# A change to a kernel

A Trainium2 kernel in Tile. Each change is traced through the code before it is run; then its result is given, and at the end why.

## The inputs

From the reference program:

~~~python
D_MODEL = 1024
BATCH = 1
SEQ = 512
DEPTH = 1
N_META = 16
EPS = 1e-6
NEG_INF = -1e30
MLA_HEADS = 16
Q_RANK = 256
KV_RANK = 128
NOPE_DIM = 64
ROPE_DIM = 32
V_DIM = 64
ROPE_THETA = 10000.0
Q_BLOCK = 128
SSM_HEADS = 16
SSM_HEAD_DIM = 64
D_INNER = SSM_HEADS * SSM_HEAD_DIM
SSM_GROUPS = 2
HEADS_PER_GROUP = SSM_HEADS // SSM_GROUPS
D_STATE = 64
CONV_WIDTH = 4
CONV_DIM = D_INNER + 2 * SSM_GROUPS * D_STATE
CHUNK = 128
N_EXPERT_GROUPS = 4
EXPERTS_PER_GROUP = 8
N_EXPERTS = N_EXPERT_GROUPS * EXPERTS_PER_GROUP
TOP_K = 2
D_EXPERT = 256
PROJ_SIZES = (Q_RANK, KV_RANK, ROPE_DIM, D_INNER, CONV_DIM, SSM_HEADS, D_MODEL, D_MODEL)
D_IN_PROJ = Q_RANK + KV_RANK + ROPE_DIM + D_INNER + CONV_DIM + SSM_HEADS + 2 * D_MODEL
kernel_name = "hybrid_mla_ssd_gated_hmoe"
~~~

The reference program's inputs, by name, type and shape:

~~~text
x: float32 [1, 512, 1024]
meta_tokens: float32 [16, 1024]
norm_mix: float32 [1, 1024]
w_in: float32 [1, 1024, 4784]
mla_q_norm: float32 [1, 256]
mla_w_uq: float32 [1, 256, 1536]
mla_kv_norm: float32 [1, 128]
mla_w_ukv: float32 [1, 128, 2048]
ssm_conv_w: float32 [1, 4, 1280]
ssm_conv_b: float32 [1, 1280]
ssm_dt_bias: float32 [1, 16]
ssm_a_log: float32 [1, 16]
ssm_d_skip: float32 [1, 16]
ssm_norm: float32 [1, 1024]
w_branch_attn: float32 [1, 1024, 1024]
w_branch_ssm: float32 [1, 1024, 1024]
w_out: float32 [1, 1024, 1024]
norm_ffn: float32 [1, 1024]
moe_w_group: float32 [1, 1024, 4]
moe_b_group: float32 [1, 4]
moe_w_expert: float32 [1, 1024, 32]
moe_b_expert: float32 [1, 32]
moe_w_gate: float32 [1, 32, 1024, 256]
moe_w_up: float32 [1, 32, 1024, 256]
moe_w_down: float32 [1, 32, 256, 1024]
norm_final: float32 [1024]
~~~

## The kernel

This version passes the check below. Parts that the changes do not touch are left out, as marked.

~~~python
from contextlib import ExitStack, contextmanager
import numpy as np
import concourse.bass as bass
import concourse.tile as tile
from concourse import mybir
from concourse._compat import with_exitstack
F32 = mybir.dt.float32
F32R = mybir.dt.float32r
BF16 = mybir.dt.bfloat16
I32 = mybir.dt.int32
U32 = mybir.dt.uint32
AF = mybir.ActivationFunctionType
ALU = mybir.AluOpType
AX = mybir.AxisListType
PSUM = bass.MemoryType.PSUM
T = 512
NM = 16
L = T + NM
D = 1024
KD = 8
H = 16
NE = 32
# ... lines 23 to 30 left out
NR_ = 8
# ... lines 32 to 42 left out
CAP = 64
GCAP = 256
# ... lines 45 to 52 left out
CST = {}
# ... lines 54 to 56 left out
    CST[_n] = (_o, _o + _w)
    _o += _w
NCST = _o
# ... lines 60 to 62 left out
def hybrid_layer(ctx: ExitStack, tc, A, out):
    nc = tc.nc
    act, dve, pool, pe = nc.scalar, nc.vector, nc.gpsimd, nc.tensor
    cp = ctx.enter_context(tc.tile_pool(name="cp", bufs=1))
    sm = ctx.enter_context(tc.tile_pool(name="sm", bufs=2))
    big = ctx.enter_context(tc.tile_pool(name="big", bufs=1))
    front = ctx.enter_context(ExitStack())
    gr = front.enter_context(tc.tile_pool(name="gr", bufs=NR_))
    gp = front.enter_context(tc.tile_pool(name="gp", bufs=NG))
# ... lines 72 to 78 left out
    psp = ctx.enter_context(tc.tile_pool(name="psp", bufs=8, space=PSUM))
    drp = ctx.enter_context(tc.tile_pool(name="drp", bufs=1, space=bass.MemoryType.DRAM))
    @contextmanager
    def in_order(*engines):
# ... lines 83 to 86 left out
        for i in traced[n:]:
            if any(i.engine == e.engine for e in engines):
                k = str(i.engine)
                if k in prev:
                    tc.add_manual_dep(i, prev[k], mybir.DependencyInfo(mybir.DependencyClass.NoSync,
                                                                       mybir.DependencyReason.DATA), reason="in_order")
                prev[k] = i.name
    def ps(name):
        return psp.tile([128, 512], F32, tag="ps", name=name)
# ... lines 96 to 100 left out
    def gt(name, dt=F32, n=L, p=gp):
        return p.tile([128, GW], dt, tag="g", name=name)[:, :n]
    def glist(name, cnt, dt=F32, n=L, p=gp):
        return [gt(f"{name}{i}", dt, n, p) for i in range(cnt)]
    pv = cp.tile([128, NPV], F32, name="pv")
    cst = cp.tile([128, NCST], F32, name="cst")
# ... lines 107 to 114 left out
    ident, tri, mask_s, ones = (cs(n) for n in ("ident", "tri", "mask_s", "ones"))
    mhalf = cp.tile([128, 4], F32, name="mhalf")
    dve.memset(mhalf, -0.5)
    one1 = cp.tile([1, 4], F32, name="one1")
    dve.memset(one1, 1.0)
    act.activation(one1[0:1, 0:1], one1[0:1, 0:1], AF.Square)
# ... lines 121 to 125 left out
    nc.scalar.dma_start(cst[:, :128], A["cst"][:, :128])
    for hh in range(2):
# ... lines 128 to 137 left out
    ic = cs("ic")
    trib, onesb = cp.tile([128, 128], BF16, name="trib"), cp.tile([128, 128], BF16, name="onesb")
    identb, maskb = cp.tile([128, 128], BF16, name="identb"), cp.tile([128, 128], BF16, name="maskb")
    def rstd_small(dst, ssum, n, p=128, w=1):
        t = sm.tile([128, 4], F32, tag="rs", name="rs", bufs=4)
        dve.tensor_scalar(t[:p, :w], ssum, 1.0 / n, EPS, op0=ALU.mult, op1=ALU.add)
        pool.tensor_tensor(dst, t[:p, :w], mhalf[:p, :w], op=ALU.pow)
    def split_into(h, l, src):
        act.activation(h, src, AF.Copy)
        dve.tensor_sub(l, src, h.bitcast(F32))
    uh, ul = btile("uh", F32R), btile("ul", F32R)
    ssq = sm.tile([128, 16], F32, tag="ssq", name="ssq", bufs=1)
    rst = sm.tile([128, 8], F32, tag="rst", name="rst", bufs=1)
    def u_rstd(i):
        p = 128 if i < 4 else NM
        junk = gq.tile([128, 2 * GW], BF16, tag="g", name="junk")[:p, :D]
        if i < 4:
            act.activation(junk, xin[:, i], AF.Square, accum_out=ssq[:, i:i + 1])
        else:
            for hh in range(2):
                act.activation(junk[:, :T], xt[i][hh][:p], AF.Square, accum_out=ssq[:p, i + hh:i + hh + 1])
            dve.tensor_add(ssq[:p, i:i + 1], ssq[:p, i:i + 1], ssq[:p, i + 1:i + 2])
        rstd_small(rst[:p, i:i + 1], ssq[:p, i:i + 1], D, p)
# ... lines 161 to 167 left out
    def u_turn(i, hh):
# ... lines 169 to 171 left out
        if (i, hh) in gained:
            act.activation(xx, xx, AF.Copy, scale=r)
# ... lines 174 to 176 left out
        for k in range(4):
            pe.transpose(pt[:, k], xx[:, k * 128:(k + 1) * 128], ident[:p, :p])
# ... lines 179 to 188 left out
    def split_w(src, name, k, eng=dve):
# ... lines 190 to 193 left out
        act.activation(r[0], src, AF.Copy)
# ... lines 195 to 224 left out
    def rms_feat(srcs, rngs, n, tag, nf=(0, 0)):
        sqs = []
        for kk, parts in enumerate(srcs):
            sq = gt("sq" + tag)
            for p_, (n0, n1) in zip(parts, rngs):
                act.activation(sq[:, n0:n1], p_, AF.Square)
# ... lines 231 to 240 left out
        pp, pb = ps("rs" + tag), [ps("rb" + tag) for _ in range((len(blocks) + 3) // 4)]
        for b, (t0, t1) in enumerate(blocks):
            for kk, sq in enumerate(sqs):
                pe.matmul(pp[:t1 - t0, b:b + 1], sq[:, t0:t1], ones[:, 0:1], start=(kk == 0), stop=(kk == len(sqs) - 1),
                          skip_group_check=True)
        m, rs = (sm.tile([128, 8], F32, tag="rf" + x, name="rf" + x, bufs=2) for x in "ms")
        full = sum(t1 - t0 == 128 for t0, t1 in blocks)
        for c0, c1, p in ((0, full, 128), (full, len(blocks), NM)):
            if c1 > c0:
                dve.tensor_scalar(m[:p, c0:c1], pp[:p, c0:c1], 1.0 / n, EPS, op0=ALU.mult, op1=ALU.add)
                pool.tensor_tensor(rs[:p, c0:c1], m[:p, c0:c1], mhalf[:p, :c1 - c0], op=ALU.pow)
        if nf[1]:
            filler(nf[1])
        r = gt("rinv" + tag)
        for b, (t0, t1) in enumerate(blocks):
            p = t1 - t0
            pe.matmul(pb[b // 4][:, (b % 4) * 128:(b % 4) * 128 + p], rs[:p, b:b + 1].to_broadcast([p, 128]),
                      ident[:p, :p], start=True, stop=True)
        for i, x in enumerate(pb):
            t0 = n0 + i * 512
            act.activation(r[:, t0:min(t0 + 512, n1)], x[:, :min(512, n1 - t0)], AF.Copy)
# ... lines 262 to 268 left out
    with in_order(act, dve, pool, pe, nc.sync):
# ... lines 270 to 296 left out
        nc.sync.dma_start(cst[:, 128:], A["cst"][:, 128:])
# ... lines 298 to 310 left out
    for d_, s_ in ((trib, cs("before")), (onesb, ones), (identb, ident), (maskb, mask_s)):
# ... lines 312 to 314 left out
    cwh = cp.tile([128, 50], F32, name="cwh")
    tc.keep_in_program_order(dve.tensor_scalar(cwh, pv[:, cw0:cw0 + 50], 0.5, None, op0=ALU.mult))
    xs = btile("xs", tag="v")
    bT = gt("bT")
    cd = glist("cd", 2, n=T)
    def conv_tile(j):
        pj = first[1] if j == 8 else proj_full(3 + j if j < 8 else j - 7, f"xbc{j}")
        xp = gt("xp", n=3 + L)
        acc = gt("cacc")
        pool.memset(xp[:, :3], 0.0)
        for p_, (n0, n1) in zip(pj, HALF):
            act.activation(xp[:, 3 + n0:3 + n1], p_, AF.Copy)
        act.activation(acc, xp[:, 3:], AF.Identity, scale=cwh[:, j * 4 + 3:j * 4 + 4], bias=cwh[:, 40 + j:41 + j])
# ... lines 328 to 342 left out
    dtr, krp = gt("dtr"), gt("krp")
    rope_k = gt("rope_k")
# ... lines 345 to 348 left out
    kro = gt("kro")
# ... lines 350 to 353 left out
    id16 = cst[64:80, CST["ident"][0] + 64:CST["ident"][0] + 80]
# ... lines 355 to 365 left out
    act.activation(aa, aa, AF.Exp, scale=-1.0)
# ... lines 367 to 380 left out
    dve.scalar_tensor_tensor(av, dtT, -1.0, nA[:, None, :].to_broadcast([128, 5, H]), op0=ALU.mult, op1=ALU.mult)
# ... lines 382 to 384 left out
    pe.matmul(pac[:, :64], tri, av[:, :4].rearrange("p c h -> p (c h)"), start=True, stop=True)
    pe.matmul(pac[:, 64:128], ones, av[:, :4].rearrange("p c h -> p (c h)"), start=True, stop=True)
    pe.matmul(pac[:NM, 128:144], tri[:NM, :NM], av[:NM, 4], start=True, stop=True)
# ... lines 388 to 398 left out
    pe.transpose(pat[:64, :128], acs[:, :4].rearrange("p c h -> p (c h)"), ident)
# ... lines 400 to 406 left out
    def latent_kv(_):
        p_ckv = proj_full(11, "ckv")
        r = rms_feat([p_ckv], HALF, 128, "kv", (1, 1))
        ckvn = gt("ckvn")
# ... lines 411 to 413 left out
    def latent_q(k):
        lat[k] = proj_x(12 + k, f"cq{k}")
        if k:
            r = rms_feat([[lat[0]], [lat[1]]], [(0, T)], 256, "q", (1, 1))
            for k in range(2):
                cqn = gt("cqn", n=T)
                dve.scalar_tensor_tensor(cqn, lat[k], pvs("g_q", k), r[:, :T], op0=ALU.mult, op1=ALU.mult)
                split_into(cqh[k], cql[k], cqn)
    ckh, ckl = gt("ckh", F32R), gt("ckl", F32R)
# ... lines 423 to 427 left out
    def gate_z(j):
        pz = proj_x(14 + j, f"z{j}")
        tz = gt("tz", n=T, p=gr)
        act.activation(tz, pz, AF.Tanh, scale=0.5)
        dve.scalar_tensor_tensor(tz, tz, 1.0, pz, op0=ALU.add, op1=ALU.mult)
        sz.append(tz)
    def gate_attn(j):
        pg = proj_x(30 + j, f"ga{j}")
        act.activation(ga[j], pg, AF.Tanh, scale=0.5)
    sg = []
    def gate_ssm(j):
        pg = proj_x(22 + j, f"gs{j}")
        sg.append(gt("sg", n=T))
        return act.activation(sg[j], pg, AF.Tanh, scale=0.5)
# ... lines 442 to 447 left out
    def ssd_a(c):
# ... lines 449 to 464 left out
        for hh in range(2):
            px = ps("px")
            for j in range(4):
                pe.transpose(px[:n, j * 128:(j + 1) * 128], xs[:, hh * 4 + j, t0:t0 + n], ident)
            hs = slice(hh * 8, hh * 8 + 8)
            xv = xdt[hh][:n].rearrange("s j (e p) -> s (j e) p", e=2)
            dve.tensor_mul(xv, px[:n].rearrange("s (e p) -> s e p", p=64),
                           dtT[:n, c, hs][:, :, None].to_broadcast([n, 8, 64]))
            if c != 3:
                pool.tensor_tensor(xdd[hh][:n].rearrange("s j (e p) -> s (j e) p", e=2), xv,
                                   dec[:n, c, hs][:, :, None].to_broadcast([n, 8, 64]), op=ALU.mult)
        if c != 3:
            pb = ps("pb")
            pe.transpose(pb[:n, :128], bT[:, t0:t0 + n], ident)
            act.activation(bdup[:n], pb[:n, :128].rearrange("s (g n) -> s g n", g=2)[:, :, None, :]
                           .to_broadcast([n, 2, 2, 64]), AF.Copy)
        if c != 4:
            eal = sx.tile([128, 2, 4], F32, tag="eal", name="eal", bufs=2)
            for g in range(2):
                act.activation(ce[g], ce[g], AF.Exp)
                dve.tensor_copy(eal[:, g], ce[g][:, :, 127])
                pool.tensor_tensor(ce[g], ce[g], cd[g][:, c * 128:(c + 1) * 128][:, None, :].to_broadcast([128, 4, 128]),
                                   op=ALU.mult)
            cbm = sx.tile([128, 2, 128], F32, tag="cbm", name="cbm", bufs=2)
            for g in range(2):
# ... lines 490 to 492 left out
                dve.tensor_mul(cbm[:, g], pcb[:, :128], tri)
            for i in range(4):
# ... lines 495 to 498 left out
                dve.tensor_mul(lm[i], lm[i], cbm[:, i // 2][:, None, :].to_broadcast([128, 4, 128]))
        st_[c] = n, t0, xdt, xdd, bdup, lm, ce, eal
    def ssd_b(c):
        n, t0, xdt, xdd, bdup, lm, ce, eal = st_.pop(c)
        prev, nxt = bd[c % 2], bd[0 if c == 4 else (c + 1) % 2]
        if c not in (3, 4):
            for g in range(2):
                for e in range(2):
                    r0 = slice(e * 64, (e + 1) * 64)
                    pool.tensor_tensor(nxt[g][r0, :, r0], prev[g][r0, :, r0],
                                       eal[r0, g][:, :, None].to_broadcast([64, 4, 64]), op=ALU.mult)
# ... lines 510 to 522 left out
        if c != 4:
            for g in range(2):
                py = ps("py")
                for j4 in range(4):
                    o = py[:, j4 * 128:(j4 + 1) * 128]
                    pe.matmul(o, prev[g][:, j4], ce[g][:, j4], start=True, stop=False, skip_group_check=True)
                    for e in range(2):
                        pe.matmul(o[e * 64:(e + 1) * 64], xdt[g][:, j4, e * 64:(e + 1) * 64],
                                  lm[2 * g + j4 // 2][:, 2 * (j4 % 2) + e], start=False, stop=True, skip_group_check=True)
# ... lines 532 to 537 left out
    def filler(n):
        for _ in range(min(n, len(fill))):
# ... lines 540 to 552 left out
    yh, yl = btile("yh", F32R, T, tag="v"), glist("yl", 8, F32R, T, gr)
# ... lines 554 to 596 left out
    wk_ = [(gt("wkh", F32R, T), gt("wkl", F32R, T)) for _ in range(2)]
    with in_order(act, dve):
        kvh, kvl = split_w(wkv[:, D:], "wv", 2)
        for i in range(2):
            split_into(*wk_[i], wkv[:, i * 512:(i + 1) * 512])
        for b in range(5):
            n = 128 if b < 4 else NM
            t0 = b * 128
            for hh in range(2):
                pvv = ps("pvv")
                mm3(pvv[:n], [((ckh[:, t0:t0 + n], ckl[:, t0:t0 + n]), (kvh[:, hh], kvl[:, hh]))])
                act.activation(vt[:, b, hh * 512:(hh + 1) * 512] if b < 4 else vm[hh][:NM], pvv[:n], AF.Copy)
    oh = btile("oh", F32R, T, tag="v")
    oh = [oh[:, j] for j in range(8)]
    ol = glist("ol", 8, F32R, T, gr)
    amask, rq_c, rq_s = gt("amask", p=gq), gt("rq_c", n=T, p=gq), gt("rq_s", n=T, p=gq)
# ... lines 613 to 618 left out
    ones_row = ones[96:97, 0:1].to_broadcast([1, L])
    for kh_, kl_ in ksets:
        split_into(kh_[64:96], kl_[64:96], kro[64:96])
        act.activation(kh_[96:97], ones_row, AF.Copy)
# ... lines 623 to 636 left out
    def q_weights(c, i):
        r = glist("wqs", 2, F32R, T, gr if c and i else gp)
# ... lines 639 to 644 left out
    def rope(n):
# ... lines 646 to 648 left out
        if i == 0:
            pr = ps("pr")
            q_mm(pr, rotw[g4 // 2], (g4 % 2) * 128)
            ra, rb = used[:2] if g4 > 1 else [gt("ra", n=T, p=p) for p in ((gr, gr) if g4 else (gq, gl_))]
            act.activation(ra, pr, AF.Copy)
# ... lines 654 to 662 left out
    def rope_split(g4):
        if g4 in rot:
            parts = [gt("rs", F32R, T, p) for p in ((gr, gr) if g4 else (gl_, gp))]
            split_into(*parts, rot[g4])
            rot[g4] = parts
    def prep(j):
# ... lines 669 to 675 left out
        for e in range(2):
# ... lines 677 to 680 left out
            for p_, (n0, n1) in zip(pk, ((0, 264), (264, 528))):
                act.activation(kh_[0:64, n0:n1], p_[r0, :264], AF.Copy)
                dve.tensor_sub(kl_[0:64, n0:n1], p_[r0, :264], kh_[0:64, n0:n1].bitcast(F32))
            act.activation(qh_[0:64], pq[r0], AF.Copy, scale=qscale)
# ... lines 685 to 690 left out
    def find_max(h):
        kh_, qh_ = ksets[h % 4][0], qsets[h % 4][0]
        mx = mxs[h] = sm.tile([128, 8], F32, tag="mx", name="mx", bufs=3)
        for parts in ([(0, 0, 144), (1, 0, 272), (3, 0, 16)], [(2, 0, 400)], [(3, 16, 528)]):
            sp, c0 = ps("sp"), 0
            for i, n0, n1 in parts:
                pe.matmul(sp[:, c0:c0 + n1 - n0], qh_[0:96, i * 128:(i + 1) * 128], kh_[0:96, n0:n1], start=True, stop=True,
                          skip_group_check=True)
                c0 += n1 - n0
            c0 = 0
            for i, n0, n1 in parts:
# ... lines 702 to 704 left out
                dve.tensor_tensor_reduce(s_, s_, amask[:, L - nk + n0:L - nk + n1], 1.0, -3.0e38,
                                         op0=ALU.add, op1=ALU.max, accum_out=mx[:, n_:n_ + 1])
                c0 += n1 - n0
        dve.tensor_tensor(mx[:, 3:4], mx[:, 3:4], mx[:, 4:5], op=ALU.max)
    def put_max(h):
        qh_, mx = qsets[h % 4][0], mxs.pop(h)
        pmr = ps("pmr")
        pe.transpose(pmr[:4, :128], mx[:, :4], ident)
        mn = sx.tile([4, 128], F32R, tag="mn", name="mn", bufs=2)
        act.activation(mn, pmr[:4, :128], AF.Copy, scale=-1.0)
        last_mn[0] = nc.scalar.dma_start(qh_[96:97].bitcast(F32).rearrange("o (i n) -> o i n", i=4), mn.bitcast(F32))
    def probs(h, h1=None):
# ... lines 717 to 720 left out
        for parts in ([0], [1], [2, 3, 4]):
            if h1 is not None and parts[0] == HP:
                put_max(h1)
            st, pb = ps("st"), (pw[:, :512], pw[:, 512:], None)[parts[0]] if parts[0] < 2 else gt("pb", n=T)
# ... lines 725 to 744 left out
    def p_times_v(j, PP, eng=pool, mid=None):
        po = ps("po")
        for b in range(5):
            if b == MB and mid:
                mid()
            for e, P in enumerate(PP):
                h = 2 * j + e
                lv = vt[:, b, h * 64:(h + 1) * 64] if b < 4 else vm[h // 8][:NM, (h % 8) * 64:(h % 8 + 1) * 64]
                pe.matmul(po[e * 64:(e + 1) * 64, QB[b][0]:], lv, P[b], start=(b == 0), stop=True, skip_group_check=True)
# ... lines 754 to 764 left out
    def spread_sums(j, pl):
        ls, l8 = spare[0] if j < 5 else gt("ls", n=T), sm.tile([128, 8], F32, tag="l8", name="l8", bufs=2)
        act.activation(ls, pl, AF.Copy)
# ... lines 768 to 771 left out
    def invert(j, l8):
# ... lines 773 to 775 left out
        li = spare[1 + j % 2] if j < 5 else gt("li", n=T)
# ... lines 777 to 783 left out
    def invert_here(pl, *mid):
        li = gt("li", n=T)
# ... lines 786 to 884 left out
    def load_gu(e, parts=(0, 1)):
        if e >= NE:
# ... lines 887 to 898 left out
    def load_dn(e, parts=None):
        if e >= NE:
# ... lines 901 to 904 left out
        for c in parts or [slice(0, D)]:
# ... lines 906 to 909 left out
    with tc.issue_after(last_li[0].ins):
# ... lines 911 to 919 left out
    def m_part(x, half, k):
        if (x, half, k // 2) not in mhl:
            mhl[x, half, k // 2] = (gt(f"m{x}", F32R, T, (gl_, gp)[half])
                                    .rearrange("p (b k n) -> p b k n", b=2, k=2))
        return mhl[x, half, k // 2][:, :, k % 2]
    for j in range(8):
        pb_ = first_ba[j] if j < 2 else branch_tile("wba", j, oh, ol)
        mt = gt("mt", n=T)
# ... lines 928 to 932 left out
        if j == 6:
            with tc.issue_after(last_load[0].ins):
# ... lines 935 to 957 left out
    w1 = []
    for kh in range(2):
        t = load_w(A["wout"][2 + kh], f"wo1{kh}").rearrange("p (k c) -> p k c", k=4)
        for k in range(4):
            w1.append((gt("w1h", F32R, T), gt("w1l", F32R, T)))
            split_into(*w1[-1], t[:, k])
    wx_.close()
    mws["a"] = ctx.enter_context(tc.tile_pool(name="mwa", bufs=1, reuse_waits="tile", side="right"))
    load_dn(1)
    load_gu(3)
    load_dn(2)
# ... lines 969 to 981 stand in the diff
    vT = {}
    def out_half(b, *mid):
        po = ps("pout")
        for k in range(KD):
            out_mm(po, b, k, *w1[k])
# ... lines 987 to 993 stand in the diff
        pt = ps("pvT")
        two = b == 3 and hh
        for i in range(2):
            c = slice(i * 256, (i + 1) * 256)
            if po is not None and (two or i == 0):
                o = c if two else slice(0, 512)
# ... lines 1000 to 1007 stand in the diff
            dve.tensor_copy(t, pt)
        else:
            act.activation(t, pt, AF.Copy)
    def logits(b, hh):
        t = vT.pop((b, hh))
        if b < 2:
            if 0 not in plgs:
                plgs[0] = plgs[1] = ps("plg")
            d_ = plgs[b][:, (b * 2 + hh) * 40:(b * 2 + hh + 1) * 40]
        else:
            if hh == 0:
                plgs[b] = ps("plg")
            d_ = plgs[b][:, :40]
        for k in range(4):
            pe.matmul(d_, t[:, k * 128:(k + 1) * 128], wr[:, hh * 4 + k], start=(k == 0 and (hh == 0 or b < 2)),
                      stop=(k == 3 and (hh == 1 or b < 2)), skip_group_check=True)
    def norm_v(b):
        rs = vq[:, 8 + b:9 + b]
# ... lines 1026 to 1033 stand in the diff
        units = []
        def rtile(shape, dt=F32):
            n = nb * int(np.prod(shape)) // (2 if dt == BF16 else 1)
            for u in units:
                if u[1] + n <= GW:
                    break
            else:
                u = [gt("ru", n=GW, p=gr), 0]
                units.append(u)
            a = u[0][:, u[1]:u[1] + n]
            u[1] += n
            if dt != F32:
                a = a.bitcast(dt)
            if len(shape) == 2:
                return a.rearrange("p (b k e) -> p b k e", b=nb, k=shape[0])
# ... lines 1049 to 1055 stand in the diff
        el = lg[:, :, 8:40]
        for i in range(nb):
            b = b0 + i
            rs, c = vq[:, 8 + b:9 + b], b * 80 if b < 2 else 0
            dve.scalar_tensor_tensor(lg[:, i], plgs[b][:, c:c + 40], rs, rbias, op0=ALU.mult, op1=ALU.add)
            if b < 2:
                dve.scalar_tensor_tensor(lg[:, i], plgs[b][:, c + 40:c + 80], rs, lg[:, i], op0=ALU.mult, op1=ALU.add)
        yield
        for b in range(nb):
            dve.max(gm[:, b], lg[:, b, 0:8])
        yield
        for b in range(nb):
            dve.max_index(gi[:, b], gm[:, b], lg[:, b, 0:8])
# ... lines 1069 to 1071 left out
        dve.tensor_tensor(pen, bc(ic[:, None, 0:4], 4), bc(gf, 4), op=ALU.not_equal)
        pool.tensor_scalar(ohc[:, b0:b1, 32:], pen, -1.0, 1.0, op0=ALU.mult, op1=ALU.add)
        yield
        for b in range(nb):
            dve.scalar_tensor_tensor(elm[:, b].rearrange("p (g e) -> p g e", g=4), pen[:, b, :, None].to_broadcast([128, 4, 8]), NEG,
                                     el[:, b].rearrange("p (g e) -> p g e", g=4), op0=ALU.mult, op1=ALU.add)
        yield
        for b in range(nb):
            dve.max(mx8[:, b], elm[:, b])
        yield
        for b in range(nb):
            dve.max_index(ix[:, b], mx8[:, b], elm[:, b])
        yield
        dve.tensor_copy(idf, ix[:, :, 0:2])
        yield
        dve.tensor_tensor(ak, bc(io32[:, None, None, :], 2, 32), bc(idf[:, :, :, None], 2, 32), op=ALU.is_equal)
        yield
# ... lines 1089 to 1095 stand in the diff
        b1, mx8, lg, gm, (gd, eg) = chosen[b0][0], *chosen[b0][9:12], chosen[b0][12][:2]
        pool.tensor_tensor(gd[:, :, 0:4], lg[:, :, 0:4], gm[:, :, 0:1].to_broadcast([128, b1 - b0, 4]), op=ALU.subtract)
# ... lines 1098 to 1104 stand in the diff
        dve.reciprocal(wk[:, :, 0:1], pg)
        dve.tensor_mul(wk[:, :, 1], wk[:, :, 0], eg[:, :, 4])
        eng = pool if b1 < 4 else dve
        eng.tensor_tensor(vw[:, :, :, 0], ak, wk[:, :, :, None].to_broadcast([128, nb, 2, 32]), op=ALU.mult)
    def rank(b0):
        b1, ak, _, vw = chosen[b0][:4]
        for b in range(b0, b1):
            for b2 in range(b + 1):
                pe.matmul(rk[:, b * 36:(b + 1) * 36], trib if b2 == b else onesb, oh12s[b2],
                          start=(b2 == 0), stop=(b2 == b), skip_group_check=True)
        act.activation(rkg[:, b0:b1], ranks(b0, b1)[:, :, 32:], AF.Copy)
        act.activation(rkf[:, b0:b1], ranks(b0, b1)[:, :, 32:], AF.Identity, bias=first1)
        for k, r in enumerate((rkf, rkg)):
            pool.tensor_tensor(vw[:, :, k, 1].rearrange("p b (g e) -> p b g e", g=4),
                               ak[:, :, k].rearrange("p b (g e) -> p b g e", g=4),
                               r[:, b0:b1, :, None].to_broadcast([128, b1 - b0, 4, 8]), op=ALU.mult)
    def ranks(b0, b1):
        return rk[:, b0 * 36:b1 * 36].rearrange("p (b e) -> p b e", e=36)
    def find_slots(b0):
        b1, ak, vt_, vw, wk, rt_, rkk, rr = chosen[b0][:8]
        nb = b1 - b0
        dve.tensor_mul(rt_, ak, ranks(b0, b1)[:, :, None, :32].to_broadcast([128, nb, 2, 32]))
        dve.tensor_reduce(rkk, rt_, axis=AX.X, op=ALU.add)
        if b1 < 4:
            for b in range(nb):
                for k in range(2):
                    pool.tensor_scalar(rr[:, b, k], io64, rkk[:, b, k:k + 1], None, op0=ALU.is_equal)
            return
        dve.tensor_tensor(rr, io64[:, None, None, :].to_broadcast([128, nb, 2, 64]),
                          rkk[:, :, :, None].to_broadcast([128, nb, 2, 64]), op=ALU.is_equal)
    def place(b0, dst, v):
        b1, rr = chosen[b0][0], chosen[b0][7]
        for b in range(b0, b1):
            for k in range(2):
                for par in range(2):
                    x = chosen[b0][v][:, b - b0, k]
                    o = dst[par * 64:(par + 1) * 64, :16 if v == 2 else 32]
                    if v != 2:
# ... lines 1143 to 1164 stand in the diff
    with in_order(pe):
        turn(0, 0)
        turn(1, 0)
        po0 = out_half(0, lambda: logits(0, 0), lambda: logits(1, 0), lambda: turn(2, 0))
        po1 = out_half(1, lambda: (logits(2, 0), turn(0, 1, po0)), lambda: turn(3, 0), lambda: (logits(0, 1), norm_v(0)))
        glx.close()
        mws["d"] = ctx.enter_context(tc.tile_pool(name="mwd", bufs=1, reuse_waits="tile", side="right"))
        load_gu(5)
        for i in range(3, ND):
            if DN_AT[i] == "d":
                load_dn(i)
        po2 = out_half(2, lambda: (logits(3, 0), turn(1, 1, po1)), lambda: None, lambda: (logits(1, 1), norm_v(1)))
        c0, c2, c3 = choose(0, 2), choose(2, 3), choose(3, 4)
        steps(c0, 4)
        po3 = out_half(3, lambda: turn(2, 1, po2), lambda: (norm_v(2), steps(c0)), lambda: (logits(2, 1), rank(0)))
        in_turn = ctx.enter_context(ExitStack())
# ... lines 1181 to 1225 stand in the diff
    mws["b"] = ctx.enter_context(tc.tile_pool(name="mwb", bufs=2, reuse_waits="tile", side="right"))
# ... lines 1227 to 1236 stand in the diff
    def gather(p):
        return nc.gpsimd.indirect_dma_start(out=xgs[p % NX], out_offset=None, in_=vd,
                                            in_offset=bass.IndirectOffsetOnAxis(ap=idx[:, p:p + 1], axis=0),
                                            bounds_check=T - 1, oob_is_err=False)
# ... lines 1241 to 1251 stand in the diff
    iot = rx.tile([128, 360], F32, tag="rx", name="iot")[:, :GCAP]
    nc.sync.dma_start(iot, bcast_row(A["iota"], GCAP))
    stores = []
    def put_rows(places, rows):
        i = nc.gpsimd.indirect_dma_start(out=out, out_offset=bass.IndirectOffsetOnAxis(ap=places, axis=0),
                                         in_=rows, in_offset=None, bounds_check=T - 1, oob_is_err=False).ins
        for j in stores:
            tc.declare_no_dep(i, j, reason="rows of other tokens")
        stores.append(i)
# ... lines 1261 to 1266 stand in the diff
            nc.sync.dma_start(fv, vd[b * 128:(b + 1) * 128, :D])
            acc = ev.tile([128, D], F32, tag="yh", name="acc", bufs=1)
            dve.tensor_copy(acc, fv)
            dve.tensor_scalar(fv, fv, vq[:, 8 + b:9 + b], 2.0, op0=ALU.mult, op1=ALU.mult)
            fT = ev.tile([128, KD, 128], F32, tag="xT", name="fT", bufs=1)
            for hh in range(2):
                pt = ps("pfT")
                for k in range(4):
                    pe.transpose(pt[:, k * 128:(k + 1) * 128], fv[:, (hh * 4 + k) * 128:(hh * 4 + k + 1) * 128], ident)
                kk = slice(hh * 4, hh * 4 + 4)
                dve.tensor_mul(fT[:, kk], pt.rearrange("p (k n) -> p k n", k=4),
                               g_ffn[:, kk, None].to_broadcast([128, 4, 128]))
            with tc.For_i(0, NE, 1) as e:
                wb = fb.tile([128, 4], F32, tag="wb", name="wb")
                nc.sync.dma_start(wb, wrd[bass.ds(e, 1)].rearrange("o p b -> p (o b)"))
                fh = ev.tile([128, 256], F32, tag="th", name="fh", bufs=1).rearrange("p (f n) -> p f n", f=2)
                for f in range(2):
                    pp = []
                    for c in (f * 128, 256 + f * 128):
                        fw = fb.tile([128, KD, 128], F32, tag="fw", name="fw", bufs=3)
# ... lines 1287 to 1292 left out
                    act.activation(fh[:, f], pp[0], AF.Tanh, scale=0.5)
                    dve.scalar_tensor_tensor(fh[:, f], fh[:, f], 1.0, pp[0], op0=ALU.add, op1=ALU.mult)
                    dve.scalar_tensor_tensor(fh[:, f], fh[:, f], 0.5, pp[1], op0=ALU.mult, op1=ALU.mult)
                for hh in range(2):
                    c = slice(hh * 512, (hh + 1) * 512)
                    fd = fb.tile([128, 2, 512], F32, tag="fw", name="fd", bufs=3)
# ... lines 1299 to 1304 left out
            yo, go = ev.tile([128, D], F32, tag="yl", name="yo", bufs=1), fb.tile([128, D], F32, tag="fw", name="go", bufs=3)
            nc.sync.dma_start(go, bcast_row(A["g_fin"], D))
            fs, fi = fb.tile([128, 2], F32, tag="fs", name="fs"), fb.tile([128, 1], I32, tag="fi", name="fi")
            act.activation(yo, acc, AF.Square, scale=D ** -0.5, accum_out=fs[:, 0:1])
# ... lines 1309 to 1311 left out
            dve.tensor_mul(fs[:, 0:1], bad[:, b:b + 1], tok1[:, b:b + 1])
# ... lines 1313 to 1319 left out
    def turn_x(p, hh):
        if p > 15:
            return
        if hh == 0:
            xT[p] = ev.tile([128, KD, 128], F32, tag="xT", name="xT", bufs=1)
        t = xT[p]
        pt = ps("pxT")
        for k in range(4):
            pe.transpose(pt[:, k * 128:(k + 1) * 128], xgs[p % NX][:, (hh * 4 + k) * 128:(hh * 4 + k + 1) * 128], ident)
        kk = slice(hh * 4, hh * 4 + 4)
        dve.tensor_mul(t[:, kk], pt.rearrange("p (k n) -> p k n", k=4),
                       g_ffn[:, kk, None].to_broadcast([128, 4, 128]))
        if hh == 0:
            return
        rh = xgs[p % NX][:, D:D + 1]
        dve.tensor_copy(rsl[:, p:p + 1], rh)
        dve.scalar_tensor_tensor(wsl[:, p:p + 1], wsl[:, p:p + 1], rh, rh, op0=ALU.mult, op1=ALU.mult)
    def expert_gu(p):
        nf = 1 if p < 15 else 2
        gu = [ps("gu") for _ in range(nf)]
        th, hp = (ev.tile([128, 256], F32, tag=x, name=x, bufs=n) for x, n in (("th", 1), ("hp", 2)))
        h_[p] = hp
        n = 256 // nf
        for kh in range(2):
            for f in range(nf):
                for k in range(kh * 4, kh * 4 + 4):
                    for e in range(2):
                        r, w = slice(e * 64, (e + 1) * 64), gus[place_of(2 * p + e)][:, k]
                        if nf > 1:
                            w = w.rearrange("p (g f n) -> p g f n", g=2, f=nf)[:, :, f]
                        pe.matmul(gu[f][r, :2 * n], xT[p][:, k, r], w, start=(k == 0), stop=(k == KD - 1), skip_group_check=True)
                if kh:
                    c = slice(f * n, (f + 1) * n)
                    act.activation(th[:, c], gu[f][:, :n], AF.Tanh, scale=rsl[:, p:p + 1])
# ... lines 1354 to 1356 left out
    def expert_h(p, fs=(0, 1)):
# ... lines 1358 to 1360 left out
        for f in fs:
            pe.transpose(pt[:, f * 128:(f + 1) * 128], h_[p][:, f * 128:(f + 1) * 128], ident)
        c = slice(fs[0] * 128, (fs[-1] + 1) * 128)
        act.activation(hT_[p].rearrange("p f n -> p (f n)")[:, c], pt[:, c], AF.Copy)
    def y_start(p):
        if p < 15:
            st = rx.tile([128, 360], F32R, tag="rx", name="st")[:, :GCAP]
            r = [ev.tile([128, D], F32R, tag="y" + x, name="y" + x, bufs=1) for x in "hl"]
        else:
            st = btile("st", F32R).rearrange("p k n -> p (k n)")[:, :GCAP]
            r = [mo.tile([128, D + 1], F32R, tag=f"xg{i}", name=f"yx{i}", bufs=1)[:, :D] for i in (1, 2)]
        dve.tensor_scalar(st, iot, lpos[:, p:p + 1], None, op0=ALU.is_equal)
        y_[p] = st, *r
    def y_rest(p):
        x = xgs[p % NX][:, :D]
        act.activation(x, x, AF.Copy, scale=fst[:, p:p + 1])
    yp = {}
    def y_mm(p, f, hh):
        if f == 0:
            yp[hh] = ps("y")
        for e in range(2):
            pe.matmul(yp[hh][e * 64:(e + 1) * 64], hT_[p][:, f, e * 64:(e + 1) * 64],
                      dns[(2 * p + e) % ND][:, f, hh * 512:(hh + 1) * 512],
                      start=(f == 0), stop=(f == 1), skip_group_check=True)
    def y_split(p, hh):
        _, yh_, yl_ = y_[p]
        n = 512 if p < 15 else 256
        cc = [slice(c, c + n) for c in range(hh * 512, (hh + 1) * 512, n)]
        for c in cc:
            y = xgs[p % NX][:, c]
            dve.scalar_tensor_tensor(y, yp[hh][:, c.start - hh * 512:c.stop - hh * 512], wsl[:, p:p + 1], y, op0=ALU.mult, op1=ALU.add)
            act.activation(yh_[:, c], y, AF.Copy)
        for c in cc:
            dve.tensor_sub(yl_[:, c], xgs[p % NX][:, c], yh_[:, c].bitcast(F32))
        if hh and p + NX < 16:
            gather(p + NX)
    sums = {}
    def combine(p, hh, blocks=range(2)):
        st, yh_, yl_ = y_[p]
        c = cols(hh)
        for b in blocks:
            if p % 4 == 0:
                sums[b, hh] = ps("pc")
            for n, x in enumerate((yh_, yl_)):
                pe.matmul(sums[b, hh], st[:, b * 128:(b + 1) * 128], x[:, c], start=(n == 0 and p % 4 == 0),
                          stop=(n == 1 and p % 4 == 3), skip_group_check=True)
    def cols(hh):
        return slice(hh * 512, (hh + 1) * 512)
    gdst = cp.tile([128, 2, 4], I32, name="gdst")
# ... lines 1410 to 1423 stand in the diff
    def group_places():
        for h in range(2):
            for b in range(4):
                pe.matmul(pg[:, h], rrg[:, b, h * 128:(h + 1) * 128], gtab[:, b], start=(b == 0), stop=(b == 3),
                          skip_group_check=True)
    def group_lists():
        dve.tensor_scalar(gw[:, :, 0], pg[:, :, 0], 0.5, NONE + 1.0, op0=ALU.is_lt, op1=ALU.mult)
        dve.tensor_copy(gw[:, :, 1], pg[:, :, 1])
        dve.scalar_tensor_tensor(gw[:, :, 1], pg[:, :, 0], -1.0, gw[:, :, 1], op0=ALU.add, op1=ALU.add)
        dve.tensor_add(gdst, gw[:, :, 0], gw[:, :, 1])
    fq = sm.tile([128, 16], F32, tag="fq", name="fq", bufs=1)
    fin = []
    def row(b, hh):
        return fin[0][:, b * D + hh * 512:b * D + (hh + 1) * 512]
    def load_gain():
        fin.append(btile("fin", n=T, tag="v").rearrange("p k n -> p (k n)"))
        nc.sync.dma_start(fin[0][:, 2 * D:3 * D], bcast_row(A["g_fin"], D))
    def gfin(hh):
        return fin[0][:, 2 * D + hh * 512:2 * D + (hh + 1) * 512]
    def squares(b, hh, to=None):
        act.activation(row(b, hh) if to is None else to, sums[b, hh], AF.Square, scale=D ** -0.5,
                       accum_out=fq[:, 2 * b + hh:2 * b + hh + 1])
    def norm(b):
# ... lines 1447 to 1449 left out
    def scale(b, hh):
# ... lines 1451 to 1453 left out
    def scale_gained(b, hh):
        act.activation(row(b, hh), row(b, hh), AF.Copy, scale=fq[:, 8 + b:9 + b])
    def store(g, b):
        put_rows(gdst[:, b, g:g + 1], fin[0][:, b * D:(b + 1) * D])
    LC = [slice(0, 512), slice(512, 1024)]
    with in_order(act, dve, pe, pool, nc.sync):
        for hh in range(2):
            turn_x(0, hh)
        group_tables()
        for p in range(16):
# ... lines 1464 to 1469 left out
            if p < 15:
# ... lines 1471 to 1482 left out
                for hh in range(2):
# ... lines 1484 to 1486 left out
                    if end:
                        for b in range(2):
                            squares(b, hh)
# ... lines 1490 to 1513 left out
            if end:
                for b in range(2):
                    norm(b)
                for b in range(2):
                    for hh in range(2):
                        scale(b, hh)
                    store(p // 4 - 1, b)
        junk = ev.tile([128, KD, 128], F32, tag="xT", name="junk", bufs=1).rearrange("p k n -> p (k n)")
        for b in range(2):
            combine(15, 0, (b,))
            squares(b, 0, junk[:, :512])
# ... lines 1525 to 1527 left out
        squares(0, 1, junk[:, :512])
        squares(1, 1, junk[:, 512:])
        norm(0)
        norm(1)
        for b in range(2):
            scale_gained(b, 0)
            scale(b, 1)
            store(3, b)
PAIRED = np.arange(32).reshape(2, 16).T.ravel()
# ... lines 1537 to 1542 left out
def constants():
    c = np.zeros((128, NCST), np.float32)
    def put(name, a, p=128):
        c[:p, CST[name][0]:CST[name][0] + a.shape[1]] = a
    i = np.arange(128)
    put("ident", np.eye(128, dtype=np.float32))
    put("tri", (i[:, None] <= i[None, :]).astype(np.float32))
    put("mask_s", np.where(i[None, :] >= i[:, None], 0.0, NEG).astype(np.float32))
    put("before", (i[:, None] < i[None, :]).astype(np.float32))
    put("ic", np.concatenate([np.tile(np.arange(4, dtype=np.float32), (128, 1)),
                              np.tile(np.arange(32, dtype=np.float32), (128, 1)),
                              np.tile(np.where(np.arange(64) < CAP, np.arange(64), -1).astype(np.float32), (128, 1)),
# ... lines 1555 to 1559 left out
def rope_tables():
# ... lines 1561 to 1563 left out
    rk = np.concatenate([np.concatenate(p)[PAIRED] for p in ((co, co), (-si, si))])
    scale = np.float32(96 ** -0.5)
    rq = np.stack([np.tile(rk[i * 32:(i + 1) * 32, NM:], (4, 1)) for i in range(2)]) * scale
    return rk, rq
# ... lines 1568 to 1572 left out
def lay_out(inp):
    g = {k: np.asarray(v) for k, v in inp.items()}
    f = np.float32
    r = {"x": g["x"][0], "meta": g["meta_tokens"], "cst": constants()}
# ... lines 1577 to 1608 left out
    r["moe_gu"] = gu.reshape(NE, 8, 128, 512).transpose(0, 2, 1, 3).reshape(NE, 128, 4096)
    r["moe_dn"] = g["moe_w_down"][0].reshape(NE, 2, 128, 1024).transpose(0, 2, 1, 3).reshape(NE, 128, 2048)
    wr = np.concatenate([g["moe_w_group"][0], np.zeros((D, 4), f), g["moe_w_expert"][0]], -1)
# ... lines 1612 to 1616 left out
def kernel(**inputs):
# ... lines 1618 to 1625 left out
    out = nc.dram_tensor("out_0_dram", (T, D), F32, kind="ExternalOutput").ap()
# ... lines 1627 to 1629 left out
    return r.results[0]["out_0_dram"].reshape(1, T, D)
~~~

## The check

Each version is built for the chip and then run in the instruction-level simulator with its race detector on. The run must end, and the outputs must be finite and agree with the reference within bounds. A version can fail by a data race, a semaphore race, a deadlock, NaN or inf, wrong values, a read of memory that it has not written, or a refusal by the build. The simulator fills memory that was never written with NaN and refuses most reads of bytes that still belong to an earlier tile. Tile gives a tile its slot at its first write; tiles of one tag take their slots in the order in which the code first writes them, while other ready work may be reordered; a deadlock over slots is found when the kernel is built.

## Change 1, to the kernel above

~~~diff
--- before.py
+++ after.py
@@ -969,13 +969,13 @@
     vd = drp.tile([T, D + 1], F32, name="vd")
     vq = sm.tile([128, 16], F32, tag="vq", name="vq", bufs=1)
     plgs, rk, tb, tw = {}, ps("rk"), ps("tb"), ps("tw")
-    wrest = cp.tile([128, NE, 4], F32, name="wrest")
     io32, io64, tok1 = ic[:, 4:36], ic[:, 36:100], ic[:, 100:104]
     ohc = cp.tile([128, 4, 36], BF16, name="ohc")
     first1 = cp.tile([128, 1], F32, name="first1")
     pool.memset(first1, FIRST)
     rkg, rkf = (cp.tile([128, 4, 4], F32, name=x) for x in ("rkg", "rkf"))
-    gk, bad, fine = (cp.tile([128, 4], F32, name=x) for x in ("gk", "bad", "fine"))
+    rkc = cp.tile([128, 4, 2], F32, name="rkc")
+    vws = cst[:, CST["tri"][0]:CST["before"][1]].rearrange("p (b k v e) -> p b k v e", b=4, k=2, v=2)
     g_ffn = pv[:, PV["g_ffn"][0]:PV["g_ffn"][1]]
     tc.keep_in_program_order(dve.scalar_tensor_tensor(wr, wr, 2.0, g_ffn[:, :, None].to_broadcast([128, KD, 40]),
                                                       op0=ALU.mult, op1=ALU.mult))
@@ -987,7 +987,7 @@
             if k % 2 and k // 2 < len(mid):
                 mid[k // 2]()
         return po
-    last_rs, last_sq = [None], [None]
+    last_rs, last_vd = [None], [None]
     def turn(b, hh, po=None):
         h = h2[:, b, hh * 512:(hh + 1) * 512]
         t = vT[b, hh] = gt("vbT", n=T, p=gr)
@@ -1000,8 +1000,8 @@
                 dve.scalar_tensor_tensor(h[:, o], po[:, o], 0.5, h[:, o], op0=ALU.mult, op1=ALU.add)
             for k in (2 * i, 2 * i + 1):
                 pe.transpose(pt[:, k * 128:(k + 1) * 128], h[:, k * 128:(k + 1) * 128], ident)
-        last_sq[0] = act.activation(gt("sqv", n=T, p=gr), h, AF.Square, scale=2 * D ** -0.5, accum_out=vq[:, 2 * b + hh:2 * b + hh + 1])
-        nc.sync.dma_start(vd[b * 128:(b + 1) * 128, hh * 512:(hh + 1) * 512], h)
+        act.activation(gt("sqv", n=T, p=gr), h, AF.Square, scale=2 * D ** -0.5, accum_out=vq[:, 2 * b + hh:2 * b + hh + 1])
+        last_vd[0] = nc.sync.dma_start(vd[b * 128:(b + 1) * 128, hh * 512:(hh + 1) * 512], h)
         if two:
             return lambda: [dve.tensor_copy(t[:, i * 256:(i + 1) * 256], pt[:, i * 256:(i + 1) * 256]) for i in range(2)]
         elif hh:
@@ -1026,8 +1026,7 @@
         t = sm.tile([128, 1], F32, tag="sq1", name="ms4", bufs=4)
         dve.tensor_scalar(t, vq[:, 2 * b:2 * b + 1], vq[:, 2 * b + 1:2 * b + 2], 4 * EPS, op0=ALU.add, op1=ALU.add)
         pool.tensor_tensor(rs, t, mhalf[:, :1], op=ALU.pow)
-        q = nc.scalar if b < 3 else nc.sync
-        last_rs[0] = q.dma_start(vd[b * 128:(b + 1) * 128, D:D + 1], rs)
+        last_rs[0] = nc.scalar.dma_start(vd[b * 128:(b + 1) * 128, D:D + 1], rs)
     oh12s, chosen = [], {}
     def choose(b0, b1):
         nb = b1 - b0
@@ -1049,7 +1048,7 @@
             return a.rearrange("p (b e) -> p b e", b=nb) if shape else a
         def bc(a, *n):
             return a.to_broadcast([128, nb, *n])
-        vt_, vw, rr = rtile([2, 32]), rtile([4, 32]).rearrange("p b (k v) e -> p b k v e", k=2), rtile([2, 64])
+        vt_, vw, rr = rtile([2, 32]), vws[:, b0:b1], rtile([2, 64])
         ak, rt_, lg, elm, oh12 = rtile([2, 32]), rtile([2, 32]), rtile([40]), rtile([32]), ohc[:, b0:b1, :32]
         gm, gi, gf, pen = rtile([8]), rtile([8], U32), rtile([1]), rtile([4])
         mx8, ix, idf = rtile([8]), rtile([8], U32), rtile([2])
@@ -1089,7 +1088,7 @@
         dve.tensor_add(oh12, ak[:, :, 0], ak[:, :, 1])
         for b in range(nb):
             oh12s.append(ohc[:, b0 + b])
-        chosen[b0] = b1, ak, vt_, vw, rtile([2]), rt_, rtile([2]), rr, rtile([2]), mx8, lg, gm, [rtile(n) for n in ([5], [5], [], [1], [1], [4])]
+        chosen[b0] = b1, ak, vt_, vw, rtile([2]), rt_, rkc[:, b0:b1], rr, None, mx8, lg, gm, [rtile(n) for n in ([5], [5], [], [1])]
         yield
         pool.tensor_tensor(vt_, ak, bc(tok1[:, b0:b1, None, None], 2, 32), op=ALU.mult)
     def weigh_exp(b0):
@@ -1098,7 +1097,7 @@
         pool.tensor_tensor(gd[:, :, 4], mx8[:, :, 1], mx8[:, :, 0], op=ALU.subtract)
         act.activation(eg, gd, AF.Exp)
     def weigh(b0):
-        b1, ak, vt_, vw, wk, rt_, rkk, rr, wx, mx8, lg, gm, (gd, eg, sg_, pg, e2, _) = chosen[b0]
+        b1, ak, vt_, vw, wk, rt_, rkk, rr, wx, mx8, lg, gm, (gd, eg, sg_, pg) = chosen[b0]
         nb = b1 - b0
         dve.tensor_reduce(sg_, eg[:, :, 0:4], axis=AX.X, op=ALU.add)
         dve.scalar_tensor_tensor(pg[:, :, 0], eg[:, :, 4], 1.0, sg_, op0=ALU.add, op1=ALU.mult)
@@ -1143,22 +1142,13 @@
                         o = o.rearrange("p (v e) -> p v e", v=2)
                     pe.matmul(o, rr[:, b - b0, k], x[..., par::2],
                               start=(b == 0 and k == 0), stop=(b == 3 and k == 1), skip_group_check=True)
-    def overflow(b0):
-        b1, ak, vt_, vw, wk, rt_, rkk, rr, wx = chosen[b0][:9]
-        g4_ = chosen[b0][12][5]
-        pool.tensor_tensor(g4_, ohc[:, b0:b1, 32:], rkg[:, b0:b1], op=ALU.mult)
-        pool.tensor_tensor(g4_[:, :, :2], g4_[:, :, :2], g4_[:, :, 2:], op=ALU.add)
-        pool.tensor_tensor(gk[:, b0:b1], g4_[:, :, 0], g4_[:, :, 1], op=ALU.add)
-        bd_ = bad[:, b0:b1]
-        pool.tensor_scalar(wx, rkk, CAP - 0.5, None, op0=ALU.is_gt)
-        pool.tensor_scalar(bd_, gk[:, b0:b1], GCAP - 0.5, None, op0=ALU.is_gt)
-        pool.tensor_tensor(bd_, bd_, wx[:, :, 0], op=ALU.add)
-        pool.tensor_tensor(bd_, bd_, wx[:, :, 1], op=ALU.add)
-        pool.tensor_scalar(fine[:, b0:b1], bd_, 0.5, None, op0=ALU.is_lt)
-        pool.tensor_scalar(bd_, bd_, 0.5, None, op0=ALU.is_gt)
-        pool.tensor_tensor(wx, wk, bd_[:, :, None].to_broadcast([128, b1 - b0, 2]), op=ALU.mult)
-        pool.tensor_tensor(rt_, ak, wx[:, :, :, None].to_broadcast([128, b1 - b0, 2, 32]), op=ALU.mult)
-        pool.tensor_tensor(wrest.rearrange("p e b -> p b e")[:, b0:b1], rt_[:, :, 0], rt_[:, :, 1], op=ALU.add)
+    def left_out(gk, bad):
+        g4_, w2 = sm.tile([128, 4, 4], F32, tag="g4_", name="g4_", bufs=1), sm.tile([128, 4, 2], F32, tag="w2", name="w2", bufs=1)
+        dve.tensor_mul(g4_, ohc[:, :, 32:], rkg)
+        dve.tensor_reduce(gk, g4_, axis=AX.X, op=ALU.add)
+        dve.tensor_scalar(w2, rkc, CAP - 0.5, None, op0=ALU.is_gt)
+        dve.tensor_tensor(w2[:, :, 0], w2[:, :, 0], w2[:, :, 1], op=ALU.max)
+        dve.scalar_tensor_tensor(bad, gk, GCAP - 0.5, w2[:, :, 0], op0=ALU.is_gt, op1=ALU.max)
     def steps(g, n=99):
         for _, _ in zip(range(n), g):
             pass
@@ -1181,45 +1171,43 @@
         in_turn.enter_context(in_order(act, dve, pool))
         steps(c2, 5)
         find_slots(0)
-        weigh_exp(0)
         copies = turn(3, 1, po3)
-        steps(c2)
-        rank(2)
+        steps(c2, 3)
         copies()
         norm_v(3)
+        weigh_exp(0)
+        steps(c2)
+        logits(3, 1)
+        rank(2)
         weigh(0)
-        logits(3, 1)
         place(0, tb, 2)
+        weigh_exp(2)
         steps(c3, 10)
-        weigh_exp(2)
         steps(c3)
         find_slots(2)
         rank(3)
+        place(2, tb, 2)
+        cnt = ps("cnt")
         for b in range(4):
-            pe.matmul(rk[:, 144:176], onesb, oh12s[b][:, :32], start=(b == 0), stop=(b == 3), skip_group_check=True)
-        place(2, tb, 2)
+            pe.matmul(cnt[:, :32], onesb, oh12s[b][:, :32], start=(b == 0), stop=(b == 3))
+        place(0, tw, 3)
         find_slots(3)
         weigh_exp(3)
         place(3, tb, 2)
+        ovf, ovi = sm.tile([128, 1], F32, tag="sq1", name="ovf", bufs=4), cp.tile([128, 1], I32, name="ovi")
+        dve.tensor_reduce(ovf, cnt[:, :32], axis=AX.X, op=ALU.max)
+        dve.tensor_scalar(ovi, ovf, CAP + 0.5, None, op0=ALU.is_gt)
         weigh(2)
-        ovf, ovi = sm.tile([128, 1], F32, tag="sq1", name="ovf", bufs=4), cp.tile([128, 1], I32, name="ovi")
-        dve.tensor_reduce(ovf, rk[:, 144:176], axis=AX.X, op=ALU.max)
-        dve.tensor_scalar(ovi, ovf, CAP + 0.5, None, op0=ALU.is_gt)
         lpos = cp.tile([128, 16], F32, name="lpos")
         wsl, rsl = cp.tile([128, 16], F32, name="wsl"), cp.tile([128, 16], F32, name="rsl")
         idx = cp.tile([128, 16], I32, name="idx")
         dve.tensor_scalar(idx, tb[:, :16], float(NONE), None, op0=ALU.add)
         weigh(3)
-        for b in (0, 2, 3):
-            place(b, tw, 3)
-        dve.tensor_scalar(wsl, tw[:, :16], 2.0, None, op0=ALU.mult)
-        dve.tensor_copy(lpos, tw[:, 16:32])
+        place(2, tw, 3)
+        place(3, tw, 3)
+        act.activation(lpos, tw[:, 16:32], AF.Copy)
+        act.activation(wsl, tw[:, :16], AF.Copy, scale=2.0)
         in_turn.close()
-    n_traced = len(nc.cur_bb.bb.instructions)
-    overflow(0)
-    overflow(2)
-    overflow(3)
-    overs = nc.cur_bb.bb.instructions[n_traced:]
     front.close()
     ev = ctx.enter_context(tc.tile_pool(name="ev", bufs=2, reuse_waits="tile"))
     mws["c"] = ctx.enter_context(tc.tile_pool(name="mwc", bufs=3, reuse_waits="tile", side="right"))
@@ -1227,10 +1215,10 @@
     mo = ctx.enter_context(tc.tile_pool(name="mo", bufs=2, reuse_waits="tile", side="right"))
     xgs = [mo.tile([128, D + 1], F32, tag=f"xg{i}", name=f"xg{i}", bufs=1) for i in range(NX)]
     for x in xgs:
-        tc.add_manual_dep(act.activation(x, ident[:, 0:1].to_broadcast([128, D + 1]), AF.Copy, scale=0.0).ins, last_sq[0].ins.name,
-                          mybir.DependencyInfo(mybir.DependencyClass.NoSync, mybir.DependencyReason.DATA), reason="behind the squares")
+        tc.add_manual_dep(act.activation(x, ident[:, 0:1].to_broadcast([128, D + 1]), AF.Copy, scale=0.0).ins, last_rs[0].ins.name,
+                          mybir.DependencyInfo(mybir.DependencyClass.NoSync, mybir.DependencyReason.DATA), reason="behind the norm")
     load_gu(6)
-    with tc.issue_after(last_rs[0].ins):
+    with tc.issue_after(last_vd[0].ins):
         for i in range(3, ND):
             if DN_AT[i] == "c":
                 load_dn(i)
@@ -1241,11 +1229,8 @@
     flag = cp.tile([128, 1], F32, name="flag")
     with in_order(pool):
         for p in range(NX):
-            first3 = gather(p)
+            gather(p)
         pool.memset(flag, 0.0)
-    for i in overs:
-        tc.add_manual_dep(i, first3.ins.name, mybir.DependencyInfo(mybir.DependencyClass.NoSync, mybir.DependencyReason.DATA),
-                          reason="behind the gathers")
     fence = drp.tile([128, 1], F32, name="fence")
     with tc.issue_after(nc.sync.dma_start(fence, flag).ins):
         load_gu(EV)
@@ -1261,6 +1246,13 @@
     over = nc.values_load(ovi[0:1, 0:1], min_val=0, max_val=1)
     with tc.If(over > 0), tc.tile_pool(name="fb", bufs=1, side="right") as fb:
         wrd = drp.tile([NE, 128, 4], F32, name="wrd")
+        gk_, bad = fb.tile([128, 4], F32, tag="gk_", name="gk_"), fb.tile([128, 4], F32, tag="bad", name="bad")
+        left_out(gk_, bad)
+        wrest, wv = (fb.tile([128, n], F32, tag=x, name=x) for x, n in (("wrest", NE * 4), ("wv", NE)))
+        wrest = wrest.rearrange("p (e b) -> p e b", b=4)
+        for b in range(4):
+            dve.tensor_add(wv, vws[:, b, 0, 0], vws[:, b, 1, 0])
+            dve.tensor_scalar(wrest[:, :, b], wv, bad[:, b:b + 1], None, op0=ALU.mult)
         nc.sync.dma_start(wrd.rearrange("e p b -> p e b"), wrest)
         for b in range(4):
             fv = fb.tile([128, D], F32, tag="fw", name="fv", bufs=3)
@@ -1410,14 +1402,16 @@
     gtab = cp.tile([128, 4, 2, 4], BF16, name="gtab")
     rrg = ev.tile([128, D], F32R, tag="yh", name="rrg", bufs=1)[:, :T].bitcast(BF16).rearrange("p (b n) -> p b n", b=4)
     gw = cp.tile([128, 2, 2, 4], F32, name="gw")
-    fst = cp.tile([128, 16], F32, name="fst")
+    fst, gk, bad = (cp.tile([128, n], F32, name=x) for x, n in (("fst", 16), ("gk", 4), ("bad", 4)))
     def group_tables():
         goh = ohc[:, :, 32:]
+        left_out(gk, bad)
+        dve.tensor_scalar(bad, bad, -1.0, 1.0, op0=ALU.mult, op1=ALU.add)
         dve.tensor_scalar(fst, lpos, FIRST, None, op0=ALU.is_ge)
         dve.scalar_tensor_tensor(lpos, fst, -FIRST, lpos, op0=ALU.mult, op1=ALU.add)
         for b in range(4):
             dve.tensor_scalar(rrg[:, b], iot, gk[:, b:b + 1], None, op0=ALU.is_equal)
-        dve.scalar_tensor_tensor(gtab[:, :, 0], goh, ic[:, 104:105], fine[:, :, None].to_broadcast([128, 4, 4]),
+        dve.scalar_tensor_tensor(gtab[:, :, 0], goh, ic[:, 104:105], bad[:, :, None].to_broadcast([128, 4, 4]),
                                  op0=ALU.mult, op1=ALU.mult)
         dve.tensor_mul(gtab[:, :, 1], goh, ic[:, 105:109, None].to_broadcast([128, 4, 4]))
     pg = ps("pg")[:, :16].rearrange("p (b v g) -> p b v g", b=2, v=2)
~~~

### Trace

1. Hunks in order.
   - `wrest`, `gk`, `bad` and `fine` leave `cp`. `rkc` [128,4,2] enters. `vws` becomes a view of the `cst` columns from `tri` to `before`.
   - `last_sq` becomes `last_vd`, which holds the sync store of `h`. `norm_v` always stores `rs` from `nc.scalar`.
   - In `choose`, `vw` comes from `vws` and the rank slot from `rkc`. The small list shrinks to four.
   - `overflow` is replaced by `left_out`, all on `dve`.
   - The routing order is rearranged. `cnt` gets its own PSUM tile. `lpos` and `wsl` are written by `act`.
   - The `xgs` fills hang behind `last_rs`, and the loads behind `last_vd`. The dependencies of `overs` go.
   - The fallback builds `wrest` in `fb`. `group_tables` builds `gk` and `bad`.

2. Does `vws` have the right size? The split `b=4, k=2, v=2` with e of 32 needs 4·2·2·32 = 512 columns. `tri`, `mask_s` and `before` are each 128 wide, and `ones` is used as a 128-wide matrix. Four such blocks give exactly 512. The table order is in left-out lines 54 to 56. With `ones` between `mask_s` and `before` the view fits. `ident` is the first 128 columns by the split DMA, so it lies outside.

3. Does anything still need the overwritten constants? `trib`, `onesb` and `maskb` are casts in their own `cp` tiles. `rank` and `cnt` read `trib` and `onesb`. `tri` is last printed in `ssd_a`, `ones` in `rms_feat` and `ones_row`. All of these are traced before `choose`, so the write after read is tracked on the tile `cst`. Later transposes read `ident`, and the routing reads `ic`. No later printed read of `tri`, `mask_s` or `ones` exists.

4. Who fills `vw`? `rank(b0)` writes `vw[:, :, k, 1]` and `weigh(b0)` writes `vw[:, :, :, 0]`.
   - Block 0: `rank(0)` runs in `out_half(3)` and `weigh(0)` before `place(0, tw, 3)`.
   - Block 2: `rank(2)` and `weigh(2)` both precede `place(2, tw, 3)`.
   - Block 3: `rank(3)` and `weigh(3)` both precede `place(3, tw, 3)`.
   - The slice `chosen[b0][3][:, b - b0, k]` is [128,2,32]. With `par::2` it is [128,2,16], which matches `o` split from 32 columns.
   - Both halves are therefore written before each read.

5. Tuple positions. Index 4 is `wk`, 5 `rt_`, 6 `rkc[:, b0:b1]`, 7 `rr`, 8 None, 9 to 11 `mx8, lg, gm`, 12 the list of four. `weigh` unpacks 13 entries with four names in the last. `find_slots` takes `[:8]` and `weigh_exp` takes `[9:12]` and `[12][:2]`. `wx` is unpacked as None and not used. Every access agrees.

6. Is any routing read early after the move? Index 2, `vt_`, is written after the last yield of `choose`.
   - `steps(c0)` without a limit has finished before `rank(0)`, so `find_slots(0)` and `place(0, tb, 2)` have their inputs.
   - `steps(c2, 5)`, `steps(c2, 3)` and `steps(c2)` lead to `chosen[2]` and `oh12s[2]` before `rank(2)`. `zip(range(n), g)` takes range first, so no step is lost at the limit.
   - `weigh_exp(2)` comes after that.
   - `c3` first reads `plgs[3]` and `vq[:, 11]`. `copies()`, `norm_v(3)` and `logits(3, 1)` all precede `steps(c3, 10)`.
   - `rank(3)` and the `cnt` loop find `oh12s[3]`, because the full `steps(c3)` comes first.

7. PSUM for `cnt`. It adds one bank to a tag of 8. At its first write `rk` and `tb` live. The `plg` banks have been read by the first step of each generator, and `po3` and `pt` by `turn(3, 1)` and `copies()`. `tw` follows, for four long-lived banks at most. Every reader that frees an older bank stands earlier in program order, so no slot cycle forms.

   The accumulation starts at b=0 and ends at b=3, alone in its bank. The Trainium skill's PSUM page says a `first_mm` clears bits over the whole bank on the quadrants it writes, so its own bank is the safer place. `place` interleaves `tb` and `tw`, which are separate banks. In each, `start` fires for block 0, k=0, once per parity, and partitions 0–63 and 64–127 are disjoint quadrants.

8. Slots of `gr`. For nb=2 the first unit holds `vt_` 128, `rr` 256 and `ak` 128, which is 512. `rt_` 128, `lg` 80, `elm` 64 and the small ones fit a second unit. Without the 256 columns of `vw` the demand falls, and no unit is held for an overflow step after the routing. Slot pressure cannot rise from this.

9. Cross-engine waits. The `rs` store of block 3 now sits on the ACT queue in `in_order`. It waits for `pool`'s pow, which waits for `dve`'s sum, which waits for the squares, traced earlier on ACT. The chain points backwards only. `vd` column D is then read by `gather`. Tile tracks the DRAM tile, so the gather waits on the scalar DMA's completion semaphore, as the skill's DMA page asks of a DMA that reads what another wrote.

10. Do the new ordering edges name the proper engine? The fills are on ACT and `last_rs` is a DMA issued from ACT. `issue_after(last_vd)` orders instructions on sync, and `last_vd` is the sync store of `turn(3, 1)`. Both are backward edges. The removed edge from `overs` to `first3` only delayed pool work that no longer exists.

11. `left_out` values. `g4_` is one-hot times `rkg`, and its sum over four groups is the group rank, as before. `w2` marks ranks above 63.5 and is reduced by max. `bad = max(gk > 255.5, w2)` is 0 or 1. `group_tables` turns it into 1 − `bad`, which equals the old `fine`. Its inputs `ohc`, `rkg` and `rkc` are `cp` tiles, fully written for b = 0..3 by `choose`, ranks and slots 0, 2 and 3. `front.close()` does not touch them. Shapes [128,4,4] to [128,4] fit, all operands lie in SBUF, and the sums land in F32.

12. Fallback. `wv` adds `vws[:, b, 0, 0]` and `vws[:, b, 1, 0]`, both [128,32], which are the weight parts for k=0 and 1. Times `bad[:, b:b+1]` this equals the old `wrest`. The `(e b)` view matches the DMA. The later `bad[:, b:b + 1]` finds the `fb` tile. The tags `g4_` and `w2` with one buffer are written in the branch and again after it. Tile orders those tracked uses. `gk` and `bad` in `cp` are bound before `group_tables()` is called.

13. `lpos` and `wsl` on ACT: the Copy reads F32 from `tw` after its last matmul and writes SBUF. `lpos` carries small integers, and the scale of 2 on `wsl` is exact. `dve` changes `lpos` later under a tracked dependency.

14. Weighing. No fault was reached. The riskiest access is `vw` inside `cst`. It rests on the casts `trib`/`onesb`/`maskb`, on the tracked overlap and on a 512-column range whose table line is left out. The forecast is that the version passes.

Verdict before the run: it passes the check (chance of passing: 83 in 100).

### Result

The version passed the check. It also gave the right result on a Trainium2 chip.

## Why change 1 passed

A near version deadlocked:

~~~text
DeadlockException: Deadlock detected!
Tile pfT_5367 (needed by I-5336, BassTileConditionalBlock from kernel.py::1245) is waiting for a slot of tag 'ps' of pool 'psp' (bufs=8); only 1 of that tag's slots is held (by tw_4869), but this control-flow block can't start until as many are free as its body uses.
If the tiles on a line above must be live at the same time, raise bufs= for their tag or give some of them another tag.
  line 1622, in kernel: with _tile.TileContext(nc, schedule_with_timeline_sim=True) as tc:
~~~

From that version to this one:

~~~diff
--- before.py
+++ after.py
@@ -1206,4 +1206,6 @@
         place(2, tw, 3)
         place(3, tw, 3)
+        act.activation(lpos, tw[:, 16:32], AF.Copy)
+        act.activation(wsl, tw[:, :16], AF.Copy, scale=2.0)
         in_turn.close()
     front.close()
@@ -1323,6 +1325,4 @@
             return
         rh = xgs[p % NX][:, D:D + 1]
-        if p == 0:
-            dve.tensor_scalar(wsl, tw[:, :16], 2.0, None, op0=ALU.mult)
         dve.tensor_copy(rsl[:, p:p + 1], rh)
         dve.scalar_tensor_tensor(wsl[:, p:p + 1], wsl[:, p:p + 1], rh, rh, op0=ALU.mult, op1=ALU.mult)
@@ -1408,5 +1408,4 @@
         left_out(gk, bad)
         dve.tensor_scalar(bad, bad, -1.0, 1.0, op0=ALU.mult, op1=ALU.add)
-        dve.tensor_copy(lpos, tw[:, 16:32])
         dve.tensor_scalar(fst, lpos, FIRST, None, op0=ALU.is_ge)
         dve.scalar_tensor_tensor(lpos, fst, -FIRST, lpos, op0=ALU.mult, op1=ALU.add)
~~~

The easiest place to break was the PSUM bank held by `tw`. Further on, `tc.If(over > 0)` opens a block whose body allocates `ps` tiles such as `pt = ps("pfT")`. The rule comes from the message: the block "can't start until as many are free as its body uses". The tag has `bufs=8`, and the message finds only one slot held, by `tw_4869`, so the body likely needs all eight.

The near version read `tw` only behind the block. `wsl` was filled in `turn_x` under `if p == 0:`, and `lpos` was copied in `group_tables`. The block waited for the bank of `tw`, and the bank waited for readers placed after the block. The build found that cycle.

This version reads both halves right after `place(3, tw, 3)`, with `act.activation(lpos, tw[:, 16:32], AF.Copy)` and `act.activation(wsl, tw[:, :16], AF.Copy, scale=2.0)`. No later printed line reads `tw`.

The other long-lived banks also finish before the block: `tb` at the `idx` line, `cnt` at the `ovf` reduction, and `rk` at its printed reads in `find_slots` and `rank`. `pg` is first written after the block, by `group_places`.

The trace in hindsight. The forecast was right. Steps 7 and 13 came closest to the decisive point, without reaching it. Step 7 counts four long-lived banks (`rk`, `tb`, `cnt`, `tw`), a correct count, but tests no slot against the block under `tc.If(over > 0)`. Step 13 checks the two ACT copies for values and order, and does not say that they free the bank before the block. Step 2 rests on the left-out column table, and step 3 on left-out cast lines. Both doubts are settled for this check and the chip run by the right result. The fallback of step 12 ran only if the inputs overflow a slot limit, which nothing printed shows; its values count as not run.

To carry over. When a change moves the last read of a PSUM tile, check whether that read still precedes any conditional block whose body allocates from the same tag. A tile held across such a block, with its readers behind it, can deadlock the build even when it holds one slot of eight.
